# A change to a kernel

A Trainium2 kernel in raw Bass. Each change is traced through the code before it is run; then its result is given, and at the end why.

## The inputs

From the reference program:

~~~python
D_MODEL = 1024
BATCH = 1
SEQ = 256
DEPTH = 2
CHUNK = 64
MIX_WIDTH = D_MODEL
N_MIXERS = 4
GROUP_WIDTH = MIX_WIDTH // N_MIXERS
POOL_WINDOWS = (2, 4, 8, 16)
POOL_GROUP = GROUP_WIDTH // len(POOL_WINDOWS)
SGU_HEADS = 4
SGU_BLOCK = 128
SGU_HEAD_DIM = GROUP_WIDTH // SGU_HEADS
LRU_BLOCKS = 4
LRU_BLOCK_DIM = GROUP_WIDTH // LRU_BLOCKS
CONV_WIDTH = 4
LRU_C = 8.0
HGRN_HEADS = 4
HGRN_HEAD_DIM = GROUP_WIDTH // HGRN_HEADS
N_IN_SLICES = 9
IN_WIDTH = N_IN_SLICES * GROUP_WIDTH
D_FF = 7 * D_MODEL // 2
N_EXPERTS = 8
TOP_K = 2
N_DENSE = (DEPTH + 1) // 2
N_MOE = DEPTH // 2
EPS = 1e-6
MIN_FORGET = 1e-30
kernel_name = 'hybrid_stream_block'
~~~

The reference program's inputs, by name, type and shape:

~~~text
x: float32 [1, 256, 1024]
c: float32 [1, 1024]
w_mod: float32 [2, 1024, 6144]
b_mod: float32 [2, 6144]
norm_mix: float32 [2, 1024]
norm_ffn: float32 [2, 1024]
norm_final: float32 [1024]
w_in: float32 [2, 1024, 2304]
w_out: float32 [2, 1024, 1024]
pool_w: float32 [2, 4, 64, 64]
pool_scale: float32 [2, 256]
pool_out_norm: float32 [2, 256]
sgu_ws: float32 [2, 4, 128, 128]
sgu_b: float32 [2, 4, 128]
sgu_out_norm: float32 [2, 256]
conv_w: float32 [2, 4, 256]
conv_b: float32 [2, 256]
lru_wa: float32 [2, 4, 64, 64]
lru_ba: float32 [2, 256]
lru_wx: float32 [2, 4, 64, 64]
lru_bx: float32 [2, 256]
lru_lambda: float32 [2, 256]
lru_out_norm: float32 [2, 256]
hgrn_gamma: float32 [2, 256]
hgrn_out_norm: float32 [2, 256]
ffn_w1: float32 [1, 1024, 3584]
ffn_w3: float32 [1, 1024, 3584]
ffn_w2: float32 [1, 3584, 1024]
router_w: float32 [1, 1024, 8]
router_b: float32 [1, 8]
moe_w1: float32 [1, 8, 1024, 3584]
moe_w3: float32 [1, 8, 1024, 3584]
moe_w2: float32 [1, 8, 3584, 1024]
~~~

## The kernel

This version passes the check below. Parts that the changes do not touch are left out, as marked.

~~~python
from contextlib import ExitStack
import concourse.bass as bass
from concourse import mybir
P = 128
D = 1024
KB = D // P
T = 256
TT = T // P
DEPTH = 2
G = 256
CB = G // P
HD = 64
# ... lines 13 to 16 left out
DFF = 7 * D // 2
W = 512
NJ = DFF // W
HB = W // P
NE = 8
# ... lines 22 to 27 left out
S = C // 2
# ... lines 29 to 48 left out
COLS = {n: i * G for i, n in enumerate(("pa", "pu", "pv", "px", "pg", "dq", "dfz", "di", "dg"))}
# ... lines 50 to 53 left out
FFN_ORDER = ([("w1", 0), ("w3", 0)]
             + [x for j in range(1, NJ) for x in (("w1", j), ("w3", j), ("w2", j - 1))] + [("w2", NJ - 1)])
NCH = len(FFN_ORDER)
GATHER = 4
UNITS = 2 * NCH
HIGHS = 3
assert UNITS % HIGHS == 0
QUARTERS = [u for j in range(NJ + 1) for u in
            ([(w, j, 2 * i + hb) for i in range(2) for w in ("w1", "w3") for hb in range(2)] if j < NJ else [])
# ... lines 63 to 69 stand in the diff
def _ups(J):
    halves = range(2) if len(GROUPS_OF[J]) == 2 else range(1)
    return [(w, J, h) for w in ("w1", "w3") for h in halves]
MOE_ORDER = []
# ... lines 74 to 78 left out
assert len(MOE_ORDER) == NCH
COMBINE = ((0, 0, 7), (1, 0, 4), (0, 1, 6), (1, 1, 5))
def last_unit(kind, J):
    return max(2 * i + 1 for i, c in enumerate(MOE_ORDER) if c[:2] == (kind, J))
class Steps:
    def __init__(self, sem, names):
        self.sem, self.names = sem, names
        self.count = 0
        self.index = {n: i + 1 for i, n in enumerate(names)}
    def at(self, name, rep=0):
        return rep * len(self.names) + self.index[name]
    def said(self, name):
        assert self.names[self.count % len(self.names)] == name, (self.names[self.count % len(self.names)], name)
        self.count += 1
N_ROW_LOADS = 17
STORES = 4
FIRST_CONSTS = 10
SMALL = SLOTS // 2
# ... lines 97 to 103 stand in the diff
DVE_K = 5
MIX_CONSTS = 26
# ... lines 106 to 111 stand in the diff
        ("params neg abs min gm gd0 gd1 gs gr p0 p1 c1 lb0 lb1 lbo lbn ls lk0 lk1").split(),
    "pre_a":
        ("c gexp lexp lln").split(),
    "pre_t":
# ... lines 116 to 180 left out
    "route_v":
        ("lgt lg max0 eq0 cand0 first0 pick0 lg2 max1 eq1 cand1 first1 pick1 sel diff ch1 ch0 one w1 w2 sw1 sw2 wt ch2 "
         "count idle row0 row1 token0 token1").split(),
# ... lines 184 to 190 stand in the diff
        ("rows logits pos most").split(),
    "disp_v":
        ("d00 d10 d01 d11").split(),
    "choice_v":
        ("keep c0 c1").split(),
    "split_a":
# ... lines 197 to 202 stand in the diff
        ("pos none").split(),
    "slot_a":
        ("spread").split(),
    "gather_t":
        ("g0 g1 g2 g3").split(),
# ... lines 208 to 252 left out
def hybrid_stream_block(nc, a, out):
    ctx = ExitStack()
    with ctx:
# ... lines 256 to 260 left out
        ring = shared.enter_context(nc.sbuf_tensor("ring", [P, RING, KB * W], F32))
# ... lines 262 to 267 left out
        xn = sb("xn", [P, TT, D])
# ... lines 269 to 273 left out
        ident, ones, head_ones, triu, lower, before, iota_f = (consts[:, i, :] for i in range(7))
# ... lines 275 to 329 left out
        w_high = mb("w_high", [P, HIGHS, KB * W // 2], F32R)
# ... lines 331 to 348 left out
        xn_high = mb("xn_high", [P, TT, D], F32R)
# ... lines 350 to 356 left out
        index = mb("index", [P, 2, 2, PAIR, 2 * PAIR], I32)
# ... lines 358 to 361 left out
        token_rows = nc.dram_tensor("token_rows", (T, D), F32).ap()
        expert_rows = nc.dram_tensor("expert_rows", (2 * T + P, D), F32).ap()
        bank = [ctx.enter_context(nc.psum_tensor(f"bank{i}", [P, W], F32)) for i in range(8)]
# ... lines 365 to 373 left out
        high_made = sem("high_made")
        low_made = sem("low_made")
        unit_used = sem("unit_used")
# ... lines 377 to 385 left out
        s_tokens = sem("token_rows_written")
        s_again = sem("token_rows_read_again")
        s_gathered = sem("token_rows_gathered")
        def steps(name):
            return Steps(sem(name), STEPS[name])
        pre_v, pre_a, pre_t = steps("pre_v"), steps("pre_a"), steps("pre_t")
        first_v, mod_v, mod_t, mod_e = steps("first_v"), steps("mod_v"), steps("mod_t"), steps("mod_e")
        first_t, first_a = steps("first_t"), steps("first_a")
        gate_t, gate_v = steps("gate_t"), steps("gate_v")
        norm_v, norm_a, norm_t = steps("norm_v"), steps("norm_a"), steps("norm_t")
        mix_v, mix_a, mix_t = steps("mix_v"), steps("mix_a"), steps("mix_t")
        tri_d, tri_e, tri_q = steps("tri_d"), steps("tri_e"), steps("tri_q")
        chain_v = steps("chain_v")
        res_v = steps("res_v")
        ffn_v, ffn_a = steps("ffn_v"), steps("ffn_a")
        part_a, part_v = steps("part_a"), steps("part_v")
        proj_a, proj_v = steps("proj_a"), steps("proj_v")
        ffn_h, ffn_l, ffn_u = steps("ffn_h"), steps("ffn_l"), steps("ffn_u")
        out_t, table_a, table_s = steps("out_t"), steps("table_a"), steps("table_s")
        route_v, route_a, route_t = steps("route_v"), steps("route_a"), steps("route_t")
        perm_v, even_a = steps("perm_v"), steps("even_a")
# ... lines 407 to 413 stand in the diff
        index_t, index_v, row_v, pick_v = steps("index_t"), steps("index_v"), steps("row_v"), steps("pick_v")
        comb_v, comb_a, comb_t = steps("comb_v"), steps("comb_a"), steps("comb_t")
        fill_v, fill_a, sum_v = steps("fill_v"), steps("fill_a"), steps("sum_v")
        end_v, end_a, half_t = steps("end_v"), steps("end_a"), steps("half_t")
        last_v, last_a, last_t = steps("last_v"), steps("last_a"), steps("last_t")
        def done(eng, ins, s, name, rep=0):
            s.said(name)
            eng.wait_ge(s.sem, s.at(name, rep))
# ... lines 422 to 426 left out
        def mod_src(l, part, half):
            col = MOD_COL[part] * D + half * W
# ... lines 429 to 433 left out
        def ffn_src(kind, j):
            if kind == "w2":
                return a["ffn_w2"][0].rearrange("(b p) n -> p b n", p=P)[:, j * W // P:(j + 1) * W // P, :]
            return a[f"ffn_{kind}"][0].rearrange("(k p) n -> p k n", p=P)[:, :, j * W:(j + 1) * W]
# ... lines 438 to 442 left out
        def mod_chunk(l, part, half):
            n = MOD_PARTS.index(part)
# ... lines 445 to 467 left out
        for kind, j in FFN_ORDER:
            chunks.append((("ffn", kind, j), ffn_src(kind, j), (ffn_u, "q", QUARTER[kind, j, 3])))
            if kind == "w3" and j == 0:
                mod_chunks(0, "g2")
            elif kind == "w3":
# ... lines 473 to 481 left out
        def wide(key):
            cols = 9 * G - 4 * W if key[0] == "win" and key[2] == 4 else W
# ... lines 484 to 487 left out
        def moe_slot(u, i):
            return slot(NPRE + u * NCH + i)
        def moe_low(u, i):
            return ring_low[:, (NPRE + u * NCH + i) % RING, :]
# ... lines 492 to 495 left out
        def unit_at(r, m):
            return r * UNITS + m + 1
        def used_at(r, m):
            return r * UNITS + m + 1
# ... lines 500 to 511 left out
        def quarter(tensor, u):
            kind, j, hb = u
            place = tensor[:, number[("ffn", kind, j)] % RING, :]
            if kind == "w2":
                return place.rearrange("p (o b n) -> p o b n", o=1, n=D)[:, :, hb, :]
            return place.rearrange("p (k n) -> p k n", n=W)[:, :, hb * P:(hb + 1) * P]
        def quarter_high(m):
            t = tmp_r[:, 6 + 2 * (m % HIGHS):8 + 2 * (m % HIGHS), :].rearrange("p a n -> p (a n)")
# ... lines 520 to 534 left out
        def is_small(q, g, u):
            return q == 0 and g * PAIR + u in SMALL_AT
        def is_plain(q, g, u, m):
            return is_small(q, g, u) and m in PLAIN
        def small_rep(g, u):
            return SMALL_AT.index(g * PAIR + u)
        def split_at(q, g, u, m):
            before = NE * UNITS - N_SMALL * len(PLAIN) if q else 0
            n = 0 if q else sum(len(PLAIN) for i in SMALL_AT if i < g * PAIR + u)
# ... lines 544 to 549 stand in the diff
            return rows_apart[:, PAIR - 1, :]
        def rows_before(r):
            return r + sum(is_small(0, n // PAIR, n % PAIR) for n in range(r))
        def halves_of(j):
# ... lines 554 to 562 left out
        def _(eng):
            for n, (key, src, _) in enumerate(chunks):
# ... lines 565 to 569 left out
                if key[0] == "ffn" and key[1] == "w2":
                    dst = slot(n).rearrange("p (b n) -> p b n", n=D)
# ... lines 572 to 576 left out
                elif key == ("win", 0, WIN_ORDER[0]):
# ... lines 578 to 582 left out
            def load_pass(q):
                for c in range(NE * NCH):
# ... lines 585 to 591 left out
                    if q or c >= RING:
                        r, n = divmod(q * NE * NCH + c - RING, NCH)
                        eng.wait_ge(unit_used, used_at(r, 2 * n + 1))
# ... lines 595 to 597 left out
                    kind, j, half = MOE_ORDER[i]
                    we = a[f"moe_{kind}"][0]
                    we = we[bass.ds(number_of, 1)] if later else we[e:e + 1]
                    place = slot(NPRE + c)
                    if kind == "w2":
                        src = we.rearrange("o (b p) n -> p (o b) n", p=P)[:, j * W // P:(j + 1) * W // P, :]
                        dst = place.rearrange("p (b n) -> p b n", n=D)
                    else:
                        cols = len(GROUPS_OF[j]) * W
                        k = KB * W // cols
                        src = we.rearrange("o (k p) n -> p (o k) n", p=P)[:, half * k:(half + 1) * k, j * WIDE:j * WIDE + cols]
# ... lines 609 to 621 left out
            with eng.If(with_more):
                eng.wait_ge(gather_t.sem, gather_t.at("g3", NE // PAIR - 1))
                eng.dma_start(xn[:, :, :], token_rows[:, :].rearrange("(t p) d -> p t d", p=P)).then_inc(s_again, 16)
# ... lines 625 to 629 left out
        def _(eng):
# ... lines 631 to 733 left out
            eng.dma_start(table, xn_high[:, :, :].bitcast(F32)).then_inc(s_tokens, 16)
            eng.wait_ge(s_tokens, 16)
            eng.dma_start(table, xn_low[:, :, :].bitcast(F32), accum_op=ALU.add).then_inc(s_tokens, 16)
# ... lines 737 to 748 left out
            eng.wait_ge(gather_t.sem, gather_t.at("g3", 0))
# ... lines 750 to 774 left out
            def tokens_in(g):
                if g == 1:
                    eng.wait_ge(s_tokens, 32)
                eng.wait_ge(index_v.sem, index_v.at("i", g))
                eng.wait_ge(gather_t.sem, gather_t.at("g3", g - 1))
# ... lines 780 to 798 left out
        def _(eng):
# ... lines 800 to 843 left out
            def turn_xn(q):
                for tt in range(TT):
                    eng.wait_ge(norm_v.sem, norm_v.at(f"xn{tt}", q))
# ... lines 847 to 855 left out
            def mixers(l):
# ... lines 857 to 883 left out
                def project_three(name):
                    b = bank[GROUPS.index(name) % 3]
                    eng.wait_ge(proj_v.sem, proj_v.at("h1" if name == "di" else "dq1"))
                    w_h, w_l = proj_w_high(name), proj_w(ring_low, name)
# ... lines 888 to 1068 left out
            def down(m, j, hb, tt, half, last):
                w_h, w_l = quarter_high(m), quarter(ring_low, QUARTERS[m])
# ... lines 1071 to 1076 left out
            def ffn():
                for m, (kind, j, hb) in enumerate(QUARTERS):
# ... lines 1079 to 1081 left out
                    w_h, w_l = quarter_high(m), quarter(ring_low, QUARTERS[m])
# ... lines 1083 to 1141 left out
            def gather(b, n):
                for k in (2 * n, 2 * n + 1):
                    for tt in range(TT):
                        for part in (xn_high, xn_low):
                            ins = mm(b[:, k % 2 * T:(k % 2 + 1) * T], part[:, tt, k * P:(k + 1) * P],
                                     dispatch[:, tt, :, :].rearrange("p u n -> p (u n)"),
                                     start=tt == 0 and part is xn_high, stop=tt == TT - 1 and part is xn_low)
                mark(ins.then_inc(gather_t.sem, 1), gather_t, f"g{n}")
            def turn_rows(b, n, rep):
                for k in (2 * n, 2 * n + 1):
                    for u in range(PAIR):
                        c = k % 2 * T + u * P
                        ins = nc.tensor.transpose(b[:, c:c + P], xn[:, u, k * P:(k + 1) * P], ident)
                mark(ins.then_inc(gather_t.sem, 1), gather_t, f"g{n}")
# ... lines 1156 to 1161 left out
            def experts(q):
                eng.wait_ge(disp_v.sem, disp_v.at("d11", pair(q, 0)))
                eng.wait_ge(split_v.sem, split_v.at("x1"))
                if q:
                    eng.wait_ge(again_v.sem, again_v.at("x"))
# ... lines 1167 to 1180 left out
            def one_expert(q, g, u):
                r = expert(q, g, u)
                old = combined(q, r)
                small_one = is_small(q, g, u)
                def units_made(m):
                    if not is_plain(q, g, u, m):
# ... lines 1187 to 1189 left out
                def three(out_, x_h, x_l, w_h, w_l, first, last):
                    if small_one:
                        mm(out_, x_h, w_h, start=first, stop=False)
                        return mm(out_, x_h, w_l, start=False, stop=last)
                    mm(out_, x_h, w_h, start=first, stop=False)
                    mm(out_, x_h, w_l, start=False, stop=False)
                    return mm(out_, x_l, w_h, start=False, stop=last)
                def up(J, name, first, middle=None):
                    n_j = len(GROUPS_OF[J])
                    cols = n_j * W
                    per = KB // 2 // n_j
                    for half in range(n_j):
                        if half and middle:
                            middle()
                        if J == 0 and name == "w1":
                            eng.wait_ge(fill_v.sem, fill_v.at(f"l{u}{half}", pair(q, g)))
                        i = MOE_ORDER.index((name, J, half))
# ... lines 1207 to 1213 stand in the diff
                            w = moe_slot(u, i).rearrange("p (k n) -> p k n", n=cols)
                            for kk in range(per):
                                k = (2 * half + part) * per + kk
                                for jj in range(n_j):
                                    c = slice(jj * W, (jj + 1) * W)
                                    if is_plain(q, g, u, m):
# ... lines 1220 to 1222 left out
                                    ins = three(bank[first + jj][:, :], x_high[:, u % 2, k, :], x_low[:, u % 2, k, :],
                                                w_h[:, kk, c], w_l[:, part * per + kk, c], k == 0, k == KB - 1)
                            ins.then_inc(unit_used, 1)
                def turn(j):
                    if small_one:
                        eng.wait_ge(s_const, N_CONSTS + LATE_CONSTS)
                        eng.wait_ge(even_a.sem, even_a.at(f"q{j}", small_rep(g, u)))
                        for n, part in enumerate((act_s, act_m)):
# ... lines 1231 to 1241 left out
                def down(j):
                    i = MOE_ORDER.index(("w2", j, 0))
                    eng.wait_ge(moe_v.sem, moe_v.at(f"al{j}", r))
# ... lines 1245 to 1251 stand in the diff
                            for bb in range(HB // 2):
                                hb = part * HB // 2 + bb
                                h = slice(hb * P, (hb + 1) * P)
                                if is_plain(q, g, u, m):
                                    ins = mm(bank[4 + half][:, :], act_high[:, j % 2, h].bitcast(F32),
                                             moe_slot(u, i).rearrange("p (b n) -> p b n", n=D)[:, hb, c],
                                             start=j == 0 and hb == 0, stop=j == NJ - 1 and hb == HB - 1)
                                    continue
                                ins = three(bank[4 + half][:, :], act_high[:, j % 2, h], act_low[:, j % 2, h],
                                            w_h[:, bb, c], w_l[:, hb, c], j == 0 and hb == 0,
                                            j == NJ - 1 and hb == HB - 1)
                        ins.then_inc(unit_used, 1)
                def last_down(j):
                    i = MOE_ORDER.index(("w2", j, 0))
                    eng.wait_ge(moe_v.sem, moe_v.at(f"al{j}", r))
                    w_l = moe_low(u, i).rearrange("p (b n) -> p b n", n=D)
                    for half in range(2):
# ... lines 1269 to 1275 stand in the diff
                                h = slice(hb * P, (hb + 1) * P)
                                ins = three(bank[4 + half][:, :], act_high[:, j % 2, h], act_low[:, j % 2, h],
                                            w_h[:, bb, c], w_l[:, hb, c], False, hb == HB - 1)
                            if half:
                                ins.then_inc(unit_used, 1)
                        if half == 0:
                            mark(ins.then_inc(half_t.sem, 1), half_t, "y")
                def ups_read(j):
                    if small_one:
# ... lines 1285 to 1318 left out
                elif r:
# ... lines 1320 to 1326 left out
                more = u == PAIR - 1 and not is_last(q, g, u)
                after = pair(q, g) + 1
                eng.wait_ge(moe_v.sem, moe_v.at("al3", r))
                if ahead:
                    eng.wait_ge(disp_v.sem, disp_v.at("d11", after))
                    index_sums(g + 1)
                if more and q:
                    eng.wait_ge(disp_v.sem, disp_v.at("d11", after))
                    gather(bank[6], 0)
                    gather(bank[7], 1)
                elif more:
                    eng.wait_ge(s_gathered, 16 * PAIR * after)
# ... lines 1339 to 1342 left out
                if more:
                    eng.wait_ge(fill_a.sem, fill_a.at("x1", after))
                    fetch(bank[6], 2)
                    eng.wait_ge(fill_b.sem, fill_b.at("x3", after))
# ... lines 1347 to 1349 left out
                if more:
                    eng.wait_ge(fill_a.sem, fill_a.at("x5", after))
                turn(4)
                if more:
                    eng.wait_ge(fill_b.sem, fill_b.at("x7", after))
                if ahead:
                    eng.wait_ge(index_v.sem, index_v.at("t", after))
# ... lines 1357 to 1436 left out
        def _(eng):
# ... lines 1438 to 1502 left out
            def norm_x(q):
                for tt in range(TT):
# ... lines 1505 to 1507 left out
                    done(eng, ts_(xn[:, tt, :], x[:, tt, :], norm_s[:, 2, tt:tt + 1], None, ALU.mult).then_inc(norm_v.sem, 1),
# ... lines 1509 to 1834 left out
            def routing():
# ... lines 1836 to 1848 left out
                for n, (src, m, s) in enumerate(((lg, m1, sel1), (lg2, m2, sel2))):
# ... lines 1850 to 1869 left out
            def fill_low(part, rep, u, small_one=False):
                halves = ((0, 0, 2), (2, 2, 2)) if (u, part) == (0, 0) else ((part, 4 * part, 4),)
                for name, k, n in halves:
                    eng.wait_ge(fill_a.sem, fill_a.at(f"h{u}{name}", rep))
                    if small_one:
# ... lines 1875 to 1880 left out
            def dispatch_of(tt, rep):
                for u in range(PAIR):
                    e = rep * PAIR + u
                    slots = half_iota.rearrange("p a n -> p (a n)") if is_small(0, rep, u) else iota_f
# ... lines 1885 to 1900 left out
                         disp_v, f"d{u}{tt}", rep)
            def low(q, g, u, m):
                if is_plain(q, g, u, m):
# ... lines 1904 to 1910 stand in the diff
                done(eng, tt_(act_m[:, half, :], bank[4 + half][:, :], gate_row[:, half * W:(half + 1) * W],
                              ALU.mult).then_inc(comb_v.sem, 1), comb_v, f"yg{half}", rep)
            def row_gate(half, r):
                eng.wait_ge(unit_used, used_at(r + 1, -1))
# ... lines 1915 to 1918 left out
            def indices(g):
# ... lines 1920 to 1928 left out
                done(eng, nc.vector.tensor_copy(index[:, g % 2, 1, :, :], sums).then_inc(index_v.sem, 1), index_v, "t", g)
                done(eng, nc.vector.tensor_copy(index[:, g % 2, 0, :, :], index_f[:, :, :]).then_inc(index_v.sem, 1), index_v, "i", g)
# ... lines 1931 to 1947 left out
            def two_experts(q, g):
                for u in range(PAIR):
                    r = expert(q, g, u)
                    old = combined(q, r)
                    first, last = is_first(q, g, u), is_last(q, g, u)
                    old_weight = choice[:, 0 if u else PAIR, 2, :] if q else None
                    more = u == PAIR - 1 and not last
# ... lines 1955 to 1968 stand in the diff
                                 moe_v, f"al{j}", r)
                    def product(j):
                        if small_one:
                            return
                        eng.wait_ge(moe_a.sem, moe_a.at(f"s{j}", r))
                        eng.wait_ge(unit_used, used_at(r, last_unit("w3", j // 2)))
                        done(eng, tt_(act_m[:, j % 2, :], act_s[:, j % 2, :], bank[2 + j % 2][:, :], ALU.mult).then_inc(moe_v.sem, 1),
                             moe_v, f"m{j}", r)
                    def act_lows(j):
                        eng.wait_ge(moe_a.sem, moe_a.at(f"ah{j}", r))
                        done(eng, tt_(act_low[:, j % 2, :], bank[6 + j % 2][:, :], act_high[:, j % 2, :].bitcast(F32),
# ... lines 1980 to 1987 stand in the diff
                                y_gate((m - 2) // 2, old, r)
                            else:
                                row_gate((m - 2) // 2, old)
# ... lines 1991 to 2004 left out
                        if m in (17, 20, 25, 28) and last:
                            add_rows((17, 20, 25, 28).index(m))
                        if m in (9, 10):
                            product(m - 9)
                        if m == 13 and more and q:
                            choices(g * PAIR + PAIR, g + 1)
                        if m in (13, 16) and more and q:
                            dispatch_again((m - 13) // 3, after)
                        if first and 6 <= m < 13:
                            later_order(m - 6)
                        if m in (13, 16) and ahead:
# ... lines 2016 to 2057 stand in the diff
                         slot_v, "pos")
                    done(eng, nc.vector.memset(choice[:, 1, :, :], 0.0).then_inc(slot_v.sem, 1), slot_v, "none")
                    choices(0, 0)
                    for tt in range(TT):
                        dispatch_again(tt, pair(q, 0))
                for part in range(2):
                    n = 2 * part + 1
                    eng.wait_ge(gather_t.sem, gather_t.at(f"g{n}", pair(q, 0)))
# ... lines 2066 to 2083 left out
                else:
                    eng.wait_ge(unit_used, used_at(expert(q, 0, NE), -1))
# ... lines 2086 to 2088 left out
                done(eng, tt_(y_low[:, W:D], act_m[:, 0, :], y_high[:, W:D].bitcast(F32),
                              ALU.subtract).then_inc(last_v.sem, 1), last_v, "yl0", q)
                eng.wait_ge(unit_used, used_at(expert(q, 0, NE), -1))
                done(eng, tt_(act_m[:, 1, :], bank[5][:, :], gate_row[:, W:D], ALU.mult).then_inc(last_v.sem, 1),
# ... lines 2093 to 2146 left out
            pv(tt_(e0, e0, small[:, 3, 0:CB], ALU.mult).then_inc(pre_v.sem, 1), "p0")
            pv(tt_(e1, e1, small[:, 3, 0:CB], ALU.mult).then_inc(pre_v.sem, 1), "p1")
# ... lines 2149 to 2191 left out
        def _(eng):
            act = nc.scalar.activation
            def mean_square(s, rep, after):
                unused = h_t[:, KB - 2:, :].rearrange("p k t -> p (k t)")
                for tt in range(TT):
                    for half in range(2):
                        if after is None:
                            eng.wait_ge(s_x, 16)
                        else:
                            eng.wait_ge(res_v.sem, res_v.at(f"r{4 * tt + 2 * half + 1}", after))
                        done(eng, act(unused, x[:, tt, half * W:(half + 1) * W], ACT.Square,
                                      accum_out=norm_s[:, 0, tt:tt + 1]).then_inc(s.sem, 1), s, f"sq{tt}{half}", rep)
                        if half == 0:
                            done(eng, act(norm_s[:, 3, tt:tt + 1], norm_s[:, 0, tt:tt + 1], ACT.Identity, bias=eps_col[:, 0:1],
                                          scale=1.0 / D).then_inc(s.sem, 1), s, f"b{tt}", rep)
                    done(eng, act(norm_s[:, 1, tt:tt + 1], norm_s[:, 0, tt:tt + 1], ACT.Sqrt, bias=norm_s[:, 3, tt:tt + 1],
                                  scale=1.0 / D).then_inc(s.sem, 1), s, f"rt{tt}", rep)
# ... lines 2209 to 2223 left out
            def token_high(tt):
                eng.wait_ge(norm_v.sem, norm_v.at(f"xn{tt}", 3))
                done(eng, act(xn_high[:, tt, :], xn[:, tt, :], ACT.Copy).then_inc(split_a.sem, 1), split_a, f"x{tt}")
            def mixers(l):
# ... lines 2228 to 2256 left out
                s(act(t(5), bank[4][:, :], ACT.Copy).then_inc(mix_a.sem, 1), "kt")
# ... lines 2258 to 2260 left out
                s(act(x_pad[:, :, CONV - 1:], rows2(bank[0][:, :]), ACT.Copy).then_inc(mix_a.sem, 1), "xp")
# ... lines 2262 to 2292 left out
                s(act(t(5), bank[0][:, :], ACT.Copy).then_inc(mix_a.sem, 1), "pa")
# ... lines 2294 to 2299 left out
                s(act(t(0), bank[4][:, :], ACT.Copy).then_inc(mix_a.sem, 1), "pd")
                eng.wait_ge(mix_t.sem, mix_t.at("apool", l))
                for i in range(CB):
                    c = slice(i * T, (i + 1) * T)
                    s(act(t(8)[:, c], bank[5][:, c], ACT.Copy, scale=par("pool_scale", l, i)).then_inc(mix_a.sem, 1),
# ... lines 2305 to 2323 left out
            def quarter_first(m):
                kind, j, hb = QUARTERS[m]
                if hb == 0 or kind != "w2" and hb == 2:
                    arrived(eng, ("ffn", kind, j))
                mark(act(quarter_high(m), quarter(ring, QUARTERS[m]), ACT.Copy).then_inc(ffn_h.sem, 1), ffn_h, "q")
            def proj_first(name, half):
                k = slice(half * KB // 2, (half + 1) * KB // 2)
                if name == "h":
                    ins = act(h_high[:, k, :], h_t[:, k, :], ACT.Copy)
                else:
                    ins = act(proj_w_high(name)[:, k, :], proj_w(ring, name)[:, k, :], ACT.Copy)
                mark(ins.then_inc(proj_a.sem, 1), proj_a, f"{name}{half}")
            def ffn():
                eng.wait_ge(norm_v.sem, norm_v.at("h7", 1))
                for half in range(2):
                    k = slice(half * KB // 2, (half + 1) * KB // 2)
                    done(eng, act(h_high[:, k, :], h_t[:, k, :], ACT.Copy).then_inc(part_a.sem, 1),
                         part_a, f"h{half}")
                for m, (kind, j, hb) in enumerate(QUARTERS):
                    if m >= HIGHS:
                        eng.wait_ge(ffn_u.sem, ffn_u.at("q", m - HIGHS))
                        quarter_first(m)
                    if m == len(QUARTERS) - 2:
                        arrived(eng, ("win", 1, 3))
                        eng.wait_ge(ffn_u.sem, ffn_u.at("q", QUARTER["w2", NJ - 2, 3]))
                        for half in range(2):
                            proj_first("di", half)
                    if m >= HIGHS and QUARTERS[m - HIGHS][0] == "w1" and QUARTERS[m - HIGHS][2] % 2 == 1:
                        _, jj, hh = QUARTERS[m - HIGHS]
# ... lines 2353 to 2357 left out
                        if (jj, i) == (NJ - 1, 1):
                            done(eng, act(norm_s[:, 1, 0:1], eps_col[:, 0:1], ACT.Sqrt).then_inc(table_a.sem, 1),
                                 table_a, "sqrt")
                    if (kind, hb) == ("w1", 3) and j:
                        at_highs(j - 1)
                    if (kind, j, hb) == ("w2", NJ - 2, 2):
                        at_highs(j + 1)
            def at_highs(j):
# ... lines 2366 to 2369 left out
                done(eng, act(gated_high(j), tmp[:, a0:a0 + 2, :], ACT.Copy).then_inc(part_a.sem, 1),
                     part_a, f"a{j}")
            def fill_two(b, n, rep):
                eng.wait_ge(gather_t.sem, gather_t.at(f"g{n}", rep))
                if n == 0 and not (isinstance(rep, int) and rep == 0):
                    eng.wait_ge(fill_v.sem, fill_v.at("l11", rep - 1))
                s = fill_b if n % 2 else fill_a
                for kb in (2 * n, 2 * n + 1):
                    done(eng, act(x_slots[:, kb, :, :].rearrange("p u n -> p (u n)"), b[:, kb % 2 * T:(kb % 2 + 1) * T],
                                  ACT.Identity, bias=mod_col[:, 6, kb:kb + 1],
                                  scale=mod_col[:, 7, kb:kb + 1]).then_inc(s.sem, 1), s, f"x{kb}", rep)
            def fill_high(part, rep, u, between=None, small_one=False):
                halves = ((0, 0, 2), (2, 2, 2)) if (u, part) == (0, 0) else ((part, 4 * part, 4),)
                for name, first, n in halves:
                    if name == 2 and between:
                        between()
                    k = slice(first, first + n)
                    slots = slice(0, SMALL if small_one else SLOTS)
                    done(eng, act(x_high[:, u, k, slots], x_slots[:, k, u, slots], ACT.Copy).then_inc(fill_a.sem, 1),
                         fill_a, f"h{u}{name}", rep)
            def high(q, g, u, m):
                r = expert(q, g, u)
                if is_plain(q, g, u, m):
# ... lines 2393 to 2402 stand in the diff
                     comb_a, f"yh{half}", rep)
            def two_experts(q, g):
                for u in range(PAIR):
# ... lines 2406 to 2408 left out
                    more = u == PAIR - 1 and not last
                    now, after = pair(q, g), pair(q, g) + 1
                    def act_highs(j):
                        eng.wait_ge(moe_t.sem, moe_t.at(f"t{j}", r))
                        done(eng, act(act_high[:, j % 2, :], bank[6 + j % 2][:, :], ACT.Copy).then_inc(moe_a.sem, 1),
                             moe_a, f"ah{j}", r)
                    small_one = is_small(q, g, u)
                    def copy_gate(j):
                        eng.wait_ge(unit_used, used_at(r, last_unit("w1", j // 2)))
                        if j >= 2:
                            eng.wait_ge(moe_v.sem, moe_v.at(f"m{j - 2}", r))
                        done(eng, act(act_s[:, j % 2, :], bank[j % 2][:, :], ACT.Copy).then_inc(even_a.sem, 1),
                             even_a, f"p{j}", small_rep(g, u))
                    def copy_value(j):
                        eng.wait_ge(unit_used, used_at(r, last_unit("w3", j // 2)))
                        if j >= 2:
# ... lines 2425 to 2443 stand in the diff
                        done(eng, act(act_s[:, j % 2, :], bank[j % 2][:, :], ACT.Silu).then_inc(moe_a.sem, 1),
                             moe_a, f"s{j}", r)
                    for m in range(UNITS):
                        if not first or m >= HIGHS:
# ... lines 2448 to 2505 stand in the diff
                for part in range(2):
                    fill_two(bank[4 + 2 * part], 2 * part, pair(q, 0))
                    others = fill_b.at("x7" if part else "x3", pair(q, 0))
                    if part:
                        eng.wait_ge(fill_b.sem, others)
                    fill_high(part, pair(q, 0), 0, lambda: eng.wait_ge(fill_b.sem, others))
# ... lines 2512 to 2521 left out
                done(eng, act(y_high[:, W:D], act_m[:, 0, :], ACT.Copy).then_inc(last_a.sem, 1), last_a, "yh0", q)
            def final(rep):
                unused = x_slots[:, 0:W // T, :, :].rearrange("p k u n -> p (k u n)")
                done(eng, act(norm_s[:, 1, 0:1], eps_col[:, 0:1], ACT.Sqrt).then_inc(end_a.sem, 1), end_a, "table", rep)
                for tt in range(TT):
# ... lines 2527 to 2529 left out
                    done(eng, act(norm_s[:, 3, tt:tt + 1], norm_s[:, 0, tt:tt + 1], ACT.Identity, bias=eps_col[:, 0:1],
                                  scale=1.0 / D).then_inc(end_a.sem, 1), end_a, f"b{tt}", rep)
                for tt in range(TT):
                    eng.wait_ge(last_v.sem, last_v.at(f"a{tt}1", rep))
                    done(eng, act(unused, x[:, tt, W:D], ACT.Square, accum_out=norm_s[:, 0, tt:tt + 1]).then_inc(end_a.sem, 1),
                         end_a, f"sq{tt}1", rep)
                    done(eng, act(norm_s[:, 1, tt:tt + 1], norm_s[:, 0, tt:tt + 1], ACT.Sqrt, bias=norm_s[:, 3, tt:tt + 1],
                                  scale=1.0 / D).then_inc(end_a.sem, 1), end_a, f"rt{tt}", rep)
                for half in range(2):
                    eng.wait_ge(end_v.sem, end_v.at("f1" if half else "rc1", rep))
                    o = out_place(1)[:, half * W:(half + 1) * W]
                    done(eng, act(o, o, ACT.Copy, scale=norm_s[:, 2, 1:2]).then_inc(end_a.sem, 1), end_a, f"o1{half}", rep)
                eng.dma_start(out[0, P:T, W:D], out_place(1)[:, W:D]).then_inc(s_out, 16)
# ... lines 2543 to 2555 left out
            for first in ("sh1", "sh2"):
                r, k = ROWS["b_" + first][0], 2 * KB
                col = MOD_COL[first] * D
                eng.dma_start(prow[r:r + k, :, :], a["b_mod"][:, col:col + 2 * D].rearrange("l (r p) -> r l p", p=P))\
# ... lines 2560 to 2580 left out
            for n in range(2):
                for half in range(2):
                    eng.wait_ge(first_t.sem, first_t.at(f"r{half}", n))
                    done(eng, act(mod_row[:, 2 * n + half, :], bank[half][0:1, :], ACT.Copy).then_inc(first_a.sem, 1),
# ... lines 2585 to 2639 left out
~~~

## The check

Each version is built for the chip and then run in the instruction-level simulator with its race detector on. The run must end, and the outputs must be finite and agree with the reference within bounds. A version can fail by a data race, a semaphore race, a deadlock, NaN or inf, wrong values, a read of memory that it has not written, or a refusal by the build. The simulator fills memory that was never written with NaN and refuses most reads of bytes that still belong to an earlier tile. The race detector takes semaphore waits and drains, with what follows from them, as order. Queue order serves between TensorE's matmuls and transposes, except in the row-tile case below; on another engine it does not order a compute instruction's write after an earlier compute instruction's read, whatever the distance. It also counts as data races, when nothing orders them, two engines on one PSUM bank and 32-partition quadrant, reads included; two matmuls from different row tiles of one tiling mode into one bank and quadrant; and two Pool instructions in which different Q7 cores both read or both write the same 16 partitions, the cores being counted from each operand's start partition. A wait on an engine's compute instruction covers its earlier compute instructions. Most reads of SBUF or PSUM bytes last written under another tensor's name are refused, padding included.

## Change 1, to the kernel above

~~~diff
--- before.py
+++ after.py
@@ -63,7 +63,6 @@
             + ([("w2", j - 1, hb) for hb in range(HB)] if j else [])]
 QUARTER = {u: m for m, u in enumerate(QUARTERS)}
 PAIR = 2
-TURNS = {14: (0, 1), 22: (2, 3), 34: (4, 5), 39: (6,)}
 assert PAIR * NCH % RING == 0 and NE % PAIR == 0
 GROUPS_OF = [(0, 1), (2, 3), (4, 5), (6,)]
 WIDE = 2 * W
@@ -97,7 +96,7 @@
 FIRST = 2
 LATER = NE - FIRST
 SMALL_AT = (3, 5, 6, 7)
-PLAIN = (7, 15, 23, 35, 39)
+PLAIN = (4,16,23,33,39,)
 N_SMALL = len(SMALL_AT)
 WANT = [SMALL_AT.index(n) if n in SMALL_AT else N_SMALL + sum(i not in SMALL_AT for i in range(FIRST, n))
         for n in range(FIRST, NE)]
@@ -106,6 +105,20 @@
 N_CONSTS = 86
 LATE_CONSTS = 5 + LATER
 UNUSED = 1000.0
+GATE_COPIES = {8: (0, 1), 16: (2,), 18: (3,), 27: (4,), 32: (5,), 38: (6,)}
+VALUE_COPIES = {12: (0,), 14: (1,), 19: (2,), 21: (3,), 30: (4,), 32: (5,), 38: (6,)}
+GATES = {14: (0, 1), 22: (2,), 23: (3,), 34: (4, 5), 40: (6,)}
+GATE_HIGHS = {15: (0,), 16: (1,), 23: (2,), 25: (3,), 35: (4,), 36: (5,), 40: (6,)}
+PRODUCTS = {14: (0,), 15: (1,), 22: (2,), 23: (3,), 34: (4,), 35: (5,), 40: (6,)}
+GATE_LOWS = {16: (0, 1), 24: (2,), 25: (3,), 36: (4,), 37: (5,), 40: (6,)}
+FILLS = {27: (0, 1), 32: (2, 3)}
+FILL_HIGHS = (31, 35)
+COPY_NAMES = [f"{kind}{j}" for m in range(UNITS)
+              for kind, places in (("p", GATE_COPIES), ("q", VALUE_COPIES)) for j in places.get(m, ())]
+assert all(COPY_NAMES.index(f"p{j}") < COPY_NAMES.index(f"q{j}") for j in range(NJ))
+SPLITS = [(n, m) for n in range(NE) for m in range(UNITS) if not (n in SMALL_AT and m in PLAIN)]
+SPLIT = {unit: n for n, unit in enumerate(SPLITS)}
+PLACES = HIGHS + 1
 CHAIN = CB * (NC - 1)
 STEPS = {
     "pre_v":
@@ -184,7 +197,7 @@
     "perm_v":
         ("key less rank lot over pos some count most most_i hot at order_f order sel2 at0 put0 at1 put1 row0 row1").split(),
     "even_a":
-        ("p0 p1 q0 q1 p2 p3 q2 q3 p4 p5 q4 q5 p6 q6").split(),
+        COPY_NAMES,
     "route_a":
         ("exp").split(),
     "route_t":
@@ -197,6 +210,8 @@
         ("x0 x1").split(),
     "split_v":
         ("x0 x1").split(),
+    "again_a":
+        ("x").split(),
     "again_v":
         ("x").split(),
     "slot_v":
@@ -407,7 +422,7 @@
         disp_v, choice_v = steps("disp_v"), steps("choice_v")
         split_a, split_v = steps("split_a"), steps("split_v")
         fill_b = steps("fill_b")
-        again_v = steps("again_v")
+        again_a, again_v = steps("again_a"), steps("again_v")
         slot_v, slot_a, gather_t = steps("slot_v"), steps("slot_a"), steps("gather_t")
         moe_v, moe_a, moe_t = steps("moe_v"), steps("moe_a"), steps("moe_t")
         spread_t, spread_a = steps("spread_t"), steps("spread_a")
@@ -544,6 +559,9 @@
             if is_small(q, g, u):
                 n += sum(i <= m for i in PLAIN)
             return before + (g * PAIR + u) * UNITS + m + 1 - n
+        def high_place(q, g, u, m):
+            n = m % HIGHS if q else SPLIT[g * PAIR + u, m] % PLACES
+            return xn_high[:, :, :].rearrange("p t d -> p (t d)") if n == HIGHS else w_high[:, n, :]
         def rows_place(r):
             if r == 0 or not isinstance(r, int):
                 return act_m[:, :, :].rearrange("p a n -> p (a n)")
@@ -1207,7 +1225,8 @@
                         w_l = moe_low(u, i).rearrange("p (k n) -> p k n", n=cols)
                         for part in range(2):
                             m = 2 * i + part
-                            w_h = w_high[:, m % HIGHS, :].rearrange("p (k n) -> p k n", n=cols)
+                            if not is_plain(q, g, u, m):
+                                w_h = high_place(q, g, u, m).rearrange("p (k n) -> p k n", n=cols)
                             units_made(m)
                             if m == 1 and u == 0:
                                 eng.wait_ge(fill_v.sem, fill_v.at("l02", pair(q, g)))
@@ -1245,7 +1264,8 @@
                     w_l = moe_low(u, i).rearrange("p (b n) -> p b n", n=D)
                     for part in range(2):
                         m = 2 * i + part
-                        w_h = w_high[:, m % HIGHS, :].rearrange("p (b n) -> p b n", n=D)
+                        if not is_plain(q, g, u, m):
+                            w_h = high_place(q, g, u, m).rearrange("p (b n) -> p b n", n=D)
                         units_made(m)
                         for half in range(2):
                             c = slice(half * W, (half + 1) * W)
@@ -1269,7 +1289,7 @@
                         c = slice(half * W, (half + 1) * W)
                         for part in range(2):
                             m = 2 * i + part
-                            w_h = w_high[:, m % HIGHS, :].rearrange("p (b n) -> p b n", n=D)
+                            w_h = high_place(q, g, u, m).rearrange("p (b n) -> p b n", n=D)
                             units_made(m)
                             for bb in range(HB // 2):
                                 hb = part * HB // 2 + bb
@@ -1904,7 +1924,7 @@
                     return
                 c = slice(m % 2 * (KB * W // 2), (m % 2 + 1) * (KB * W // 2))
                 eng.wait_ge(high_made, split_at(q, g, u, m))
-                tt_(moe_low(u, m // 2)[:, c], moe_slot(u, m // 2)[:, c], w_high[:, m % HIGHS, :].bitcast(F32),
+                tt_(moe_low(u, m // 2)[:, c], moe_slot(u, m // 2)[:, c], high_place(q, g, u, m).bitcast(F32),
                     ALU.subtract).then_inc(low_made, 1)
             def y_gate(half, rep, r):
                 eng.wait_ge(unit_used, used_at(r, -1))
@@ -1955,14 +1975,14 @@
                     now, after = pair(q, g), pair(q, g) + 1
                     ahead = q == 0 and u == 0 and g + 1 < NE // PAIR
                     small_one = is_small(q, g, u)
-                    def small_gates(*js):
-                        for j in js:
+                    def small_gates(m):
+                        for j in PRODUCTS.get(m, ()):
                             eng.wait_ge(moe_a.sem, moe_a.at(f"s{j}", r))
                             done(eng, tt_(act_m[:, j % 2, 0:HB * SMALL], act_s[:, j % 2, 0:HB * SMALL],
                                           bank[6 + j % 2][:, HB * SMALL:], ALU.mult).then_inc(moe_v.sem, 1),
                                  moe_v, f"m{j}", r)
-                    def small_lows(*js):
-                        for j in js:
+                    def small_lows(m):
+                        for j in GATE_LOWS.get(m, ()):
                             eng.wait_ge(moe_a.sem, moe_a.at(f"ah{j}", r))
                             done(eng, tt_(halves_of(j)[:, :, SMALL:], folded(act_m, j),
                                           halves_of(j)[:, :, 0:SMALL].bitcast(F32), ALU.subtract).then_inc(moe_v.sem, 1),
@@ -1980,8 +2000,8 @@
                                       ALU.subtract).then_inc(moe_v.sem, 1), moe_v, f"al{j}", r)
                     for m in range(UNITS):
                         if not first or m >= HIGHS:
-                            if small_one and m in TURNS:
-                                small_gates(*TURNS[m])
+                            if small_one:
+                                small_gates(m)
                             low(q, g, u, m)
                         if m in (2, 4) and not first:
                             if q:
@@ -2016,42 +2036,32 @@
                             dispatch_of((m - 13) // 3, after)
                         if m in (24, 32) and u == 0:
                             fill_low((m - 24) // 8, now, 1, is_small(q, g, 1))
-                        if m == 14:
+                        if small_one:
+                            small_lows(m)
+                        if m == 14 and not small_one:
                             if first:
                                 eng.wait_ge(s_zero, (2 * TT + 1) * 16)
-                            if small_one:
-                                small_lows(0, 1)
-                            else:
-                                act_lows(0)
-                                act_lows(1)
+                            act_lows(0)
+                            act_lows(1)
                         if m in (18, 19):
                             product(m - 16)
-                        if m == 22:
-                            if small_one:
-                                small_lows(2, 3)
-                            else:
-                                act_lows(2)
-                                act_lows(3)
+                        if m == 22 and not small_one:
+                            act_lows(2)
+                            act_lows(3)
                         if m in (30, 31):
                             product(m - 26)
                         if m in (33, 35) and more:
                             fill_low((m - 33) // 2, after, 0, not q and is_small(0, after, 0))
-                        if m == 34:
-                            if small_one:
-                                small_lows(4, 5)
-                            else:
-                                act_lows(4)
-                                act_lows(5)
+                        if m == 34 and not small_one:
+                            act_lows(4)
+                            act_lows(5)
                         if m == 37:
                             product(6)
-                        if m == 39:
-                            if small_one:
-                                small_lows(6)
-                            else:
-                                act_lows(6)
+                        if m == 39 and not small_one:
+                            act_lows(6)
             def experts(q):
                 if q:
-                    eng.wait_ge(s_again, 16)
+                    eng.wait_ge(again_a.sem, again_a.at("x"))
                     done(eng, tt_(xn_low[:, :, :], xn[:, :, :], xn_high[:, :, :].bitcast(F32),
                                   ALU.subtract).then_inc(again_v.sem, 1), again_v, "x")
                     done(eng, ts_(chosen[:, 0, 0:NE, :], chosen[:, 0, 0:NE, :], float(-SLOTS), None, ALU.add).then_inc(slot_v.sem, 1),
@@ -2393,10 +2403,15 @@
                     return
                 if m % 2 == 0:
                     moe_arrived(eng, q, g, u, m // 2)
-                if q or r or m >= HIGHS:
+                if q:
                     eng.wait_ge(unit_used, used_at(r, m - HIGHS))
+                elif SPLIT[r, m] >= PLACES:
+                    eng.wait_ge(unit_used, used_at(*SPLITS[SPLIT[r, m] - PLACES]))
+                elif m == HIGHS:
+                    eng.wait_ge(gather_t.sem, gather_t.at("g3", 0))
+                    eng.wait_ge(s_tokens, 16)
                 c = slice(m % 2 * (KB * W // 2), (m % 2 + 1) * (KB * W // 2))
-                act(w_high[:, m % HIGHS, :], moe_slot(u, m // 2)[:, c], ACT.Copy).then_inc(high_made, 1)
+                act(high_place(q, g, u, m), moe_slot(u, m // 2)[:, c], ACT.Copy).then_inc(high_made, 1)
             def y_first(half, rep):
                 eng.wait_ge(comb_v.sem, comb_v.at(f"yg{half}", rep))
                 done(eng, act(y_high[:, half * W:(half + 1) * W], act_m[:, half, :], ACT.Copy).then_inc(comb_a.sem, 1),
@@ -2425,19 +2440,20 @@
                             eng.wait_ge(moe_v.sem, moe_v.at(f"al{j - 2}", r))
                         done(eng, act(act_m[:, j % 2, :], bank[2 + j % 2][:, :], ACT.Copy).then_inc(even_a.sem, 1),
                              even_a, f"q{j}", small_rep(g, u))
-                    def small_highs(*js):
-                        for j in js:
+                    def small_steps(m):
+                        for j in GATE_COPIES.get(m, ()):
+                            copy_gate(j)
+                        for j in VALUE_COPIES.get(m, ()):
+                            copy_value(j)
+                        for j in GATES.get(m, ()):
                             eng.wait_ge(moe_t.sem, moe_t.at(f"t{j}", r))
                             done(eng, act(act_s[:, j % 2, 0:HB * SMALL], bank[6 + j % 2][:, 0:HB * SMALL],
                                           ACT.Silu).then_inc(moe_a.sem, 1), moe_a, f"s{j}", r)
-                        for j in js:
+                        for j in GATE_HIGHS.get(m, ()):
                             eng.wait_ge(moe_v.sem, moe_v.at(f"m{j}", r))
                             done(eng, act(halves_of(j)[:, :, 0:SMALL], folded(act_m, j), ACT.Copy).then_inc(moe_a.sem, 1),
                                  moe_a, f"ah{j}", r)
                     def gated(j):
-                        if small_one:
-                            copy_gate(j)
-                            return
                         eng.wait_ge(unit_used, used_at(r, last_unit("w1", j // 2)))
                         if j >= 2:
                             eng.wait_ge(moe_v.sem, moe_v.at(f"m{j - 2}", r))
@@ -2448,58 +2464,53 @@
                             high(q, g, u, m)
                         if m in (3, 5) and q:
                             y_first((m - 3) // 2, old)
-                        if m in (6, 7):
+                        if small_one:
+                            small_steps(m)
+                        if m in (6, 7) and not small_one:
                             gated(m - 6)
                         if m == 13 and (q or last):
                             at = spread_rep(q, g, u)
                             eng.wait_ge(spread_t.sem, spread_t.at("s", at))
                             done(eng, act(spread[:, :], bank[7][:, 0:T], ACT.Copy).then_inc(spread_a.sem, 1),
                                  spread_a, "s", at)
-                        if m in (10, 18, 30, 38) and small_one:
-                            j = 2 * (10, 18, 30, 38).index(m)
-                            for n in range(j, min(j + 2, NJ)):
-                                copy_value(n)
-                        if m == 14:
-                            if small_one:
-                                small_highs(0, 1)
-                            else:
-                                act_highs(0)
-                                act_highs(1)
-                        if m in (15, 16):
+                        if m == 14 and not small_one:
+                            act_highs(0)
+                            act_highs(1)
+                        if m in (15, 16) and not small_one:
                             gated(m - 13)
-                        if m == 22:
-                            if small_one:
-                                small_highs(2, 3)
-                            else:
-                                act_highs(2)
-                                act_highs(3)
-                        if m in (26, 27):
+                        if m == 22 and not small_one:
+                            act_highs(2)
+                            act_highs(3)
+                        if m in (26, 27) and not small_one:
                             gated(m - 22)
                         if m in (20, 28) and u == 0:
                             fill_high((m - 20) // 8, now, 1, None, is_small(q, g, 1))
-                        if m in (27, 28) and more:
+                        if small_one and more:
+                            for n in FILLS.get(m, ()):
+                                fill_two(bank[6 + n % 2], n, after)
+                            if m in FILL_HIGHS:
+                                part = FILL_HIGHS.index(m)
+                                fill_high(part, after, 0, None, is_small(0, after, 0))
+                        full_more = more and not small_one
+                        if m in (27, 28) and full_more:
                             fill_two(bank[m - 21], m - 27, after)
-                        if m == 30 and more:
+                        if m == 30 and full_more:
                             fill_high(0, after, 0, None, not q and is_small(0, after, 0))
-                        if m in (31, 32) and more:
+                        if m in (31, 32) and full_more:
                             fill_two(bank[m - 25], m - 29, after)
-                        if m == 33 and more:
+                        if m == 33 and full_more:
                             fill_high(1, after, 0, None, not q and is_small(0, after, 0))
-                        if m == 34:
-                            if small_one:
-                                small_highs(4, 5)
-                            else:
-                                act_highs(4)
-                                act_highs(5)
-                        if m == 36:
+                        if m == 34 and not small_one:
+                            act_highs(4)
+                            act_highs(5)
+                        if m == 36 and not small_one:
                             gated(6)
-                        if m == 39:
-                            if small_one:
-                                small_highs(6)
-                            else:
-                                act_highs(6)
+                        if m == 39 and not small_one:
+                            act_highs(6)
             def experts(q):
                 if q:
+                    eng.wait_ge(s_again, 16)
+                    done(eng, act(xn_high[:, :, :], xn[:, :, :], ACT.Copy).then_inc(again_a.sem, 1), again_a, "x")
                     eng.wait_ge(disp_v.sem, disp_v.at("d11", pair(q, 0)))
                     done(eng, act(spread[:, :].rearrange("p (t n) -> p t n", t=TT), dispatch[:, :, 0, :].bitcast(F32),
                                   ACT.Copy).then_inc(slot_a.sem, 1), slot_a, "spread")
~~~

### Trace

1. Hunks, in order.
- TURNS is removed. PLAIN goes from (7,15,23,35,39) to (4,16,23,33,39).
- New timetables (GATE_COPIES to FILL_HIGHS), COPY_NAMES, SPLITS, SPLIT, and PLACES = 4.
- even_a takes COPY_NAMES. A new step list again_a and its semaphore appear.
- high_place: w_high[0..2], or in pass 0 also xn_high as a fourth place.
- TensorE up, down and last_down read high_place, in the first two only when the unit is not plain.
- DVE low reads high_place. small_gates and small_lows run by timetable. The act_lows calls are limited to full experts. The DVE wait on s_again becomes a wait on again_a.
- ACT high has new reuse waits (unit_used, gather_t, s_tokens). small_steps and the fills run by timetable (banks 0-3, 6, 7). xn_high is rebuilt in pass 1.

2. Sizes. NCH = 21, so UNITS = 42. SPLITS has 8*42 - 4*5 = 316 entries. xn_high flattened is TT*D = 2048 elements, and w_high[:, n, :] is KB*W//2 = 2048. Both are F32R, so shape and dtype fit in SBUF. SPLIT[unit] equals split_at - 1 in pass 0, since both skip the same plain units.

3. Is the fourth place free at its first write? SPLIT[0,3] = 3, and 3 % 4 = 3. For m == HIGHS ACT waits `gather_t.at("g3", 0)` and `s_tokens, 16`. The first covers TensorE's gathers out of xn_high, which come after split_v x1, itself the GpSimd read of xn_high. The second covers the DMA out of xn_high; the accumulating DMA, issued only after that wait, reads xn_low. The first write is ordered.

4. Is a place reused too early? Entry k waits for `SPLITS[SPLIT[r, m] - PLACES]`, the unit that last held the place. Entry 4 is unit (0,4) and waits used_at(0,0) = 1. The last entry, 315, is (7,41), and waits for entry 311. In expert 7, with 39 plain, entries 315, 314, 313, 312 are units 41, 40, 38, 37, so 311 is unit 36. last_down needs 40 and 41 together, in places 2 and 3: no cycle.

5. Pass boundary. Pass 1 unit 0 waits used_at(8,-3) = 334, which is unit 39 of expert 7; place 0 was last used by unit 37, earlier. Units 1 and 2 wait 335 and 336, against last users 38 and 40. These hold if expert(1,0,0) counts as 8; the function is not printed.

6. Pass 1 xn_high: ACT waits s_again, then writes it, and DVE waits again_a. Pass 0's tail on DVE waits `used_at(expert(q, 0, NE), -1)`, all units, before last_v's yg1. ACT's wait before "yh0" is left out, so whether it bears on the order against TensorE's last read of place 3 is not seen.

7. Step names in small experts. ACT moe_a: s0 s1 at 14, ah0 at 15, ah1 at 16, s2 at 22, s3 then ah2 at 23, ah3 at 25, s4 s5 at 34, ah4 at 35, ah5 at 36, s6 ah6 at 40. The full path gives s0 s1 ah0 ah1 s2 s3 ah2 ah3 s4 s5 ah4 ah5 s6 ah6: the same order. DVE moe_v: m0, m1, al0 al1, m2, m3, al2, al3, m4, m5, al4, al5, m6, al6, also matching the full path. `said` does not fire here.

8. even_a: p0 p1, q0, q1, p2, p3, q2, q3, p4, q4, p5 q5, p6 q6. COPY_NAMES is generated by the same loop with p before q inside one m, as small_steps issues them. Deadlock through these? q2 at ACT m=19 waits al0, which DVE makes at m=16; p4 at 27 waits m2, made at 22. The ah6 step at ACT m=40 follows high(40) and waits m6, which DVE makes at m=40 before low(40), after s6. No cycle among these printed edges.

9. Removed s_zero wait: it remains under `m == 14 and not small_one`; first is expert 0, which is not in SMALL_AT, so nothing is lost. fill_a in a small expert with more is x0, x1 at 27, highs at 31, later x's at 32, highs at 35. DVE's fill_low at 33 and 35 then finds its producer at or before the matching m.

10. PLAIN now contains even units, 4 and 16; the old list was all odd. Does anything depend on parity? ACT's high reads:
`if is_plain(q, g, u, m):` / `return` / `if m % 2 == 0: moe_arrived(eng, q, g, u, m // 2)`.
The hunk begins at line 2393 with `return`, directly under the test, so no line stands between. Arrival of chunk m//2 is waited for only at the even unit, and a plain even unit returns before it.

11. By hand, expert 3 (small). m=2: moe_arrived chunk 1, copy. m=3: copy. m=4: plain, return; no wait on chunk 2. m=5: odd, so moe_arrived is skipped. SPLIT[3,5] = 3*42 + 5 - 1 = 130, so the wait is on entry 126, unit (3,0): used_at(3,0) = 127. Then `act(high_place(...), moe_slot(u, m // 2)[:, c], ACT.Copy)` reads the upper half of chunk 2's ring slot, which the load queue's DMA writes.

12. Could another ACT wait cover chunk 2's arrival? Unit (3,0) used tells of chunk 0 only. small_steps has no entry at m 4 or 5, and y_first needs q. moe_arrived for chunk 1 names a different chunk, an earlier load, so it could say nothing of a later load. TensorE may wait for the plain unit 4 (lines 1187 to 1189 are left out), but ACT waits for no use of unit 4 before unit 5. moe_arrived's body is not printed, yet a skipped call cannot help. The load waits on unit_used for the slot's old contents, never on ACT's later read. So read and DMA write are unordered.

13. The same for m=17: unit 16 is skipped. small_steps(16) makes copy_gate(2), waiting for w1 of J=1, and GATE_HIGHS' m1; neither names chunk 8's arrival. This repeats in experts 3, 5, 6 and 7. DVE's low(5) waits high_made only, so its read of the slot is also uncovered. Old PLAIN was safe here, since 7, 15, 23, 35, 39 have their even partner waiting first.

14. Weighing. The place rotation and timetables close on printed lines, apart from one left-out wait. The skipped arrival wait is missing on every schedule: ACT reads a ring slot with nothing ordering it after the DMA. The detector should report it first as a data race between the weight DMA and ACT's copy of unit 5 of expert 3.

Verdict before the run: it fails with a data race (chance of passing: 8 in 100).

### Result

The version failed with a data race.

~~~text
RaceCondition: Single-core race (core 0)
READ(ring) without proper synchronization with prior op WRITE(ring) that updates landed_4 to 336, but this READ only waited on landed_4 >= 320. The prior op is SDMA packets on HWDGE queue of SP (qSPDynamicHW) engines 0,1,2,3,4,5,6,7,8,9,10,11,12,13,14,15 (#126 on engine 0).
Prior Instruction I-386 :  SP DMACopy wait:S[unit_used]>=120 out=[dt.float32@ring_set+16384:[[24576, 128], [1024, 4], [1, 1024]], R64[SP_bcreg0_lo:SP_bcreg0_hi]] in=[dt.float32@in_moe_w3_dram_set:R[SP_tmp_376][[3584, 128], [458752, 4], [1, 1024]], R64[SP_bcreg0_lo:SP_bcreg0_hi]] queue=qSPDynamicHW mode=Copy oob_is_err=True cce_op=AluOpType.bypass single_packet=False ant_dge_precooked=True  update:S[landed_4]+=16
Current Instruction I-15285 : ACT Activation wait:S[unit_used]>=127 out=[dt.float32r@w_high_set+4096:[[6144, 128], [1, 2048]]] in=[dt.float32@ring_set+18432:[[24576, 128], [1, 2048]], 0, 1, 0] func=ActivationFunctionType.Copy  update:S[high_made]++1
~~~

## Trying a fix

Steps 10 to 13 found it: I-15285, waiting unit_used>=127, reads slot 4's upper half at ring+18432 knowing landed_4>=320; I-386 raises it to 336. Odd units after a plain partner need the arrival wait in high; TensorE's plain even units likely need it in units_made.

~~~diff
--- before.py
+++ after.py
@@ -1202,4 +1202,6 @@
                 small_one = is_small(q, g, u)
                 def units_made(m):
+                    if m % 2 == 0 and is_plain(q, g, u, m):
+                        moe_arrived(eng, q, g, u, m // 2)
                     if not is_plain(q, g, u, m):
                         eng.wait_ge(low_made, split_at(q, g, u, m))
@@ -2402,5 +2404,5 @@
                 if is_plain(q, g, u, m):
                     return
-                if m % 2 == 0:
+                if m % 2 == 0 or is_plain(q, g, u, m - 1):
                     moe_arrived(eng, q, g, u, m // 2)
                 if q:
~~~

ACT now waits for the chunk before units 5 and 17, and DVE inherits that through high_made. TensorE waits before plain units 4 and 16. The slot's next load waits for the odd unit's use, so the new waits count no later increment and close no cycle. Left-out lines may already hold the TensorE wait, which would only repeat it. The remaining risk is the new timetables against unseen TensorE turns, and the unseen wait before xn_high is rebuilt. Chance of passing: 77 in 100.

The patched version passed the check.

The run confirms that `or is_plain(q, g, u, m - 1)` gives ACT the missing order, and that the new TensorE wait does no harm; the patched version was not run on a chip. The ACT hunk cures the race. The TensorE hunk guessed at the lines left out of `units_made`, may repeat a wait there, and was not tested alone. The timetables and the fourth place are kept.

## Why change 1 failed

The deciding rule, from the code and the Trainium skill's DMA page, is that a load's full completion count shows that its data has landed, and that a wait for earlier loads' counts does not. The old `PLAIN` was all odd, so the even partner of each plain unit was copied and waited for the chunk first. On a chip the changed version would be exposed as well: ACT could copy stale weights.

The trace in hindsight. No further fault showed. Steps 10 and 11 decided it and hold. Step 13's second site, unit 17 after plain unit 16, is not in the message; it follows from the same code, and the patched version covers it with the same condition. Step 12 left open whether TensorE waits for a plain even unit; the run does not settle it, as the patch adds that wait anyway. Step 5 leaned on left-out code (`expert`), and step 6 left open what ACT's left-out wait before "yh0" gives, both about pass 1, whose later reload of `xn` is printed under `with eng.If(with_more):`. The passing run settles them for the checker only if its inputs take that pass, which is not shown. Step 14 claims too much when it says that the rotation and timetables close on printed lines apart from one left-out wait: step 5 also rests on `expert`, and the timetables rest on TensorE lines that are left out, such as 1285 to 1318. For pass 0 the passing run bears the timetables out, in the checker.

To carry over. When a set of skipped units changes, check whether a skipped unit carried a wait on behalf of its partner; here the arrival wait sat on even units only, so a plain even unit left its odd partner uncovered.
